# A change to a kernel

A Trainium2 kernel in raw Bass. Each change is traced through the code before it is run; then its result is given, and at the end why.

## The inputs

From the reference program:

~~~python
D_MODEL = 1024
BATCH = 1
SEQ = 2048
DEPTH = 1
GDN_HEADS = 4
GDN_DK = 128
GDN_DV = 128
CONV_K = 4
CHUNK = 64
ATTN_HEADS = 8
ATTN_DH = 64
DILATED_PAIRS = ((128, 1), (512, 4), (2048, 16))
QBLK = 128
NUM_BUCKETS = 32
REL_MAX_DIST = 2048
N_GROUPS = 4
EXPERTS_PER_GROUP = 8
N_EXPERTS = N_GROUPS * EXPERTS_PER_GROUP
TOP_K = 2
D_EXPERT = 256
MOE_BLK = 128
EPS = 1e-6
NEG_INF = -1e30
GDN_QK_W = GDN_HEADS * GDN_DK
GDN_V_W = GDN_HEADS * GDN_DV
ATTN_W = ATTN_HEADS * ATTN_DH
MIX_W = GDN_V_W + ATTN_W
GDN_CONV_W = 2 * GDN_QK_W + GDN_V_W
IN_COLS = GDN_CONV_W + GDN_V_W + 2 * GDN_HEADS + 3 * ATTN_W
kernel_name = "hybrid_gdn_dilated_attn_hmoe_block"
_drawn_inputs = setup_inputs
def setup_inputs(seed: int = 0) -> dict:
    key = jax.random.key(seed)
    ks = jax.random.split(key, 22)
    f32 = jnp.float32
    D = D_MODEL
    def nrm(k, shape, scale):
        return jax.random.normal(k, shape, f32) * scale
    dt = jnp.exp(jax.random.uniform(ks[8], (DEPTH, GDN_HEADS), f32, math.log(1e-3), math.log(1e-1)))
    return {
        "x": nrm(ks[0], (BATCH, SEQ, D), 1.0),
        "c": nrm(ks[1], (BATCH, D), 1.0),
        "w_ada": nrm(ks[2], (DEPTH, D, 6 * D), 0.5 * D ** -0.5),
        "b_ada": nrm(ks[3], (DEPTH, 6 * D), 0.02),
        "norm_mix": 1.0 + nrm(ks[4], (DEPTH, D), 0.02),
        "w_in": nrm(ks[5], (DEPTH, D, IN_COLS), D ** -0.5),
        "w_conv": nrm(ks[6], (DEPTH, CONV_K, GDN_CONV_W), CONV_K ** -0.5),
        "a_log": jnp.log(jax.random.uniform(ks[7], (DEPTH, GDN_HEADS), f32, 1.0, 16.0)),
        "dt_bias": dt + jnp.log(-jnp.expm1(-dt)),
        "gdn_norm": 1.0 + nrm(ks[9], (DEPTH, GDN_DV), 0.02),
        "attn_norm": 1.0 + nrm(ks[10], (DEPTH, ATTN_W), 0.02),
        "w_out": nrm(ks[11], (DEPTH, MIX_W, D), MIX_W ** -0.5),
        "rel_bias": nrm(ks[12], (NUM_BUCKETS, ATTN_HEADS), 0.5),
        "norm_ffn": 1.0 + nrm(ks[13], (DEPTH, D), 0.02),
        "w_router_group": nrm(ks[14], (DEPTH, D, N_GROUPS), D ** -0.5),
        "w_router_expert": nrm(ks[15], (DEPTH, D, N_EXPERTS), D ** -0.5),
        "w_gate": nrm(ks[16], (DEPTH, N_EXPERTS, D, D_EXPERT), D ** -0.5),
        "w_up": nrm(ks[17], (DEPTH, N_EXPERTS, D, D_EXPERT), D ** -0.5),
        "w_down": nrm(ks[18], (DEPTH, N_EXPERTS, D_EXPERT, D), D_EXPERT ** -0.5),
        "norm_final": 1.0 + nrm(ks[19], (D,), 0.02),
    }
def setup_inputs(seed=0):
    import zlib
    import numpy as np
    out = dict(_drawn_inputs(seed))
    spreads = {}
    factors = {'norm_mix': 3.374,
     'gdn_norm': 4.375,
     'attn_norm': 3.958,
     'norm_ffn': 2.683,
     'norm_final': 2.801}
    for name, (base, spread) in spreads.items():
        noise = np.random.default_rng([zlib.crc32(name.encode()), seed]).standard_normal(out[name].shape)
        drawn = base * np.exp(spread * noise) if base else spread * noise
        out[name] = __import__('jax').numpy.asarray(drawn.astype(out[name].dtype))
    for name, factor in factors.items():
        out[name] = (out[name] * factor).astype(out[name].dtype)
    return out
~~~

## The kernel

This version passes the check below. Parts that the changes do not touch are left out, as marked.

~~~python
import concourse.bass as bass
from concourse import mybir
from contextlib import ExitStack, contextmanager
F32 = mybir.dt.float32
I32 = mybir.dt.int32
U32 = mybir.dt.uint32
ALU = mybir.AluOpType
ACT = mybir.ActivationFunctionType
AX = mybir.AxisListType
P = 128
T = 2048
NT = T // P
D = 1024
KD = D // P
EPS = 1e-6
# ... lines 16 to 21 left out
AH = 8
DH = 64
AW = AH * DH
BR = ((1, 16), (4, 4), (16, 1))
NB = len(BR)
# ... lines 27 to 31 left out
UN = 4
# ... lines 33 to 35 left out
SB = 32
# ... lines 37 to 50 left out
WGU = KD * 2 * DE
WD = DE // P * D
def bucket_constants():
# ... lines 54 to 70 left out
    for n, (dil, _) in enumerate(BR):
# ... lines 72 to 80 left out
class Chain:
    def __init__(self, eng, sem):
        self.eng, self.sem, self.base, self.n = eng, sem, 0, 0
    def __call__(self, ins):
        self.n += 1
        ins.then_inc(self.sem, 1)
        self.eng.wait_ge(self.sem, self.base + self.n)
    @contextmanager
    def loop(self, times, per):
        start, self.n = self.base + self.n, 0
        with self.eng.Fori(0, times) as i:
            self.base = i * per + start
            yield i
            assert self.n == per, (self.n, per)
        self.base, self.n = start + times * per, 0
class Signal:
    def __init__(self, sem, step, credit):
        self.inc, self.step, self.credit = (sem, step), step, credit
    def n(self, n):
        return self.inc[0], n * self.step + self.credit * self.step
class Room:
    def __init__(self, nc, tag):
        self.nc, self.tag, self.ctx, self.all, self.sem_list = nc, tag, ExitStack(), [], []
    def __enter__(self):
        return self
    def __exit__(self, *a):
        self.ctx.close()
        if self.sem_list:
            self.nc.clear_and_free_semaphores(self.sem_list)
            self.nc.all_engine_barrier()
    def sb(self, name, shape, dt=F32):
        return self.ctx.enter_context(self.nc.sbuf_tensor(f"{self.tag}_{name}", shape, dt))
    def plain(self, name):
        self.sem_list.append(self.nc.alloc_semaphore(name=f"{self.tag}_{name}"))
        return self.sem_list[-1]
    def sig(self, name, step=1, credit=1):
        s = Signal(self.plain(name), step, credit)
        if credit:
            self.all.append(s)
        return s
    def sigs(self, name, n=2, step=1, credit=1):
        return [self.sig(f"{name}{k}", step, credit) for k in range(n)]
    def block(self):
        for s in self.all:
            self.nc.sync.sem_inc(s.inc[0], s.step * s.credit)
        return self.nc.Block()
def row_bc(ap, n, offset=0):
    return bass.AP(ap.tensor, ap.offset + offset, [[0, P], [1, n]])
# ... lines 129 to 134 left out
def condition_and_project(nc, m, a):
    HALVES = 2
    KH = KD // HALVES
    NW, NX = 3, 3
# ... lines 139 to 144 left out
    with Room(nc, "cp") as R:
# ... lines 146 to 156 left out
        junk = R.sb("junk", [P, D])
        eps = R.sb("eps", [P, 1])
        ss = R.sb("ss", [P, NX])
        ps = m.ps
        S = R.sigs
# ... lines 162 to 164 left out
        w_in, bb_in, x_in = S("w_in", NW, 16), S("bb_in", 2, 16), S("x_in", NX, 16)
        z_out, v_out = S("z_out", 2, 16), S("v_out", 2, 16)
        eps_set, w_used, acc_ready, sum_done, mod_ready, gain_ready = (R.sig(n) for n in ("eps_set", "w_used", "acc_ready", "sum_done", "mod_ready", "gain_ready"))
        std_ready, xg_ready, h_ready, tr_done, ht_ready = (R.sig(n) for n in ("std_ready", "xg_ready", "h_ready", "tr_done", "ht_ready"))
        a_done, b_done, c_done, za_ready, zb_ready, vb_ready, vc_ready, ba_ready = (R.sig(n) for n in ("a_done", "b_done", "c_done", "za_ready", "zb_ready", "vb_ready", "vc_ready", "ba_ready"))
        dve_self, act_self = R.plain("dve_self"), R.plain("act_self")
        gain, shift, gain2 = m.mod[:, D:2 * D], m.mod[:, 0:D], m.mod[:, 4 * D:5 * D]
# ... lines 172 to 177 left out
        with R.block() as block:
            @block.sync
            def _(sp):
# ... lines 181 to 188 left out
                def load_bias(n):
                    if n >= 2:
                        sp.wait_ge(*mod_ready.n(n - 1))
                    sp.dma_start(bb[:, n % 2, :], row_bc(a["b_ada"], BANK, n * BANK)).then_inc(*bb_in[n % 2].inc)
                def load_x(t):
                    if t >= NX:
                        sp.wait_ge(*xg_ready.n(t - NX + 1))
                    sp.dma_start(x[:, t % NX, :], a["x"][t]).then_inc(*x_in[t % NX].inc)
# ... lines 197 to 211 left out
                sp.dma_start(nrm[:, :], row_bc(a["norm_mix"], D)).then_inc(*nrm_in.inc)
# ... lines 213 to 223 left out
                sp.dma_start(nrm[:, :], row_bc(a["norm_ffn"], D)).then_inc(*nrm_in.inc)
# ... lines 225 to 239 left out
            @block.tensor
            def _(pe):
# ... lines 242 to 282 left out
            @block.scalar
            def _(act):
                link = Chain(act, act_self)
                def squares(t):
                    b = t % NX
                    act.wait_ge(*x_in[b].n(t // NX + 1))
                    if t >= NX:
                        act.wait_ge(*xg_ready.n(t - NX + 1))
                    link(nc.scalar.activation(junk[:, :], x[:, b, :], ACT.Square, accum_out=ss[:, b:b + 1]))
                    nc.scalar.activation(ss[:, b:b + 1], ss[:, b:b + 1], ACT.Sqrt, bias=eps[:, :], scale=1.0 / D).then_inc(*std_ready.inc)
# ... lines 293 to 296 left out
                act.wait_ge(*eps_set.n(1))
# ... lines 298 to 313 left out
            @block.vector
            def _(dve):
                link = Chain(dve, dve_self)
                V = nc.vector
                def weigh(n):
# ... lines 319 to 333 left out
                    if half == HALVES - 1 or n < HALVES * FIRST:
                        dve.sem_inc(*acc_ready.inc)
# ... lines 336 to 339 left out
                def make_h(t):
                    b, c = t % 2, t % NX
                    dve.wait_ge(*std_ready.n(t + 1))
                    link(V.reciprocal(ss[:, c:c + 1], ss[:, c:c + 1]))
                    dve.wait_ge(*x_in[c].n(t // NX + 1))
                    if t >= 2:
                        dve.wait_ge(*tr_done.n(t - 1))
                    V.scalar_tensor_tensor(h[:, b, :], x[:, c, :], ss[:, c:c + 1], gain, ALU.mult, ALU.mult).then_inc(*xg_ready.inc)
                    dve.wait_ge(*xg_ready.n(t + 1))
                    V.tensor_tensor(h[:, b, :], h[:, b, :], shift, ALU.add).then_inc(*h_ready.inc)
                V.memset(eps[:, :], EPS).then_inc(*eps_set.inc)
# ... lines 351 to 359 left out
                V.scalar_tensor_tensor(gain, gain, 1.0, nrm[:, :], ALU.add, ALU.mult).then_inc(*gain_ready.inc)
# ... lines 361 to 381 left out
def project_channels(nc, m, a):
# ... lines 383 to 392 left out
    with Room(nc, "pc") as R:
# ... lines 394 to 409 left out
        junk = late[:, SB * SB:2 * SB * SB].rearrange("p (b n) -> p b n", b=2)
# ... lines 411 to 426 left out
        S = R.sigs
# ... lines 428 to 442 left out
        dve_self, act_self, pool_self = R.plain("dve_self"), R.plain("act_self"), R.plain("pool_self")
# ... lines 444 to 467 left out
        with R.block() as block:
            @block.sync
            def _(sp):
# ... lines 471 to 589 left out
            @block.gpsimd
            def _(pool):
# ... lines 592 to 601 left out
                link = Chain(pool, pool_self)
# ... lines 603 to 634 left out
            @block.tensor
            def _(pe):
# ... lines 637 to 740 left out
            @block.scalar
            def _(act):
                link = Chain(act, act_self)
# ... lines 744 to 763 left out
                def decay(c):
# ... lines 765 to 769 left out
                    nc.scalar.activation(d1[:, b, :], d1[:, b, :], ACT.Exp, scale=-1.0).then_inc(*dec_ready.inc)
                    nc.scalar.activation(d2[:, b, :], d2[:, b, :], ACT.Exp).then_inc(*dec_ready.inc)
                def squares(c, n, bank, first, done, ready):
                    act.wait_ge(*done.n(c + 1))
                    act.wait_ge(*ready.n(c))
                    for h in range(GH):
                        ins = nc.scalar.activation(junk[:, n, hs(h)], ps[:, bank, hs(h)], ACT.Square, accum_out=m.ssq[:, c, first + h:first + h + 1])
# ... lines 777 to 783 left out
                act.dma_start(al[:, :], row_bc(a["a_log"], GH)).then_inc(*small_in.inc)
                act.dma_start(dtb[:, :], row_bc(a["dt_bias"], GH)).then_inc(*small_in.inc)
# ... lines 786 to 790 left out
                link(nc.scalar.activation(t[:, 0, :, :], t[:, 0, :, :], ACT.Exp, scale=-1.0))
                nc.scalar.activation(t[:, 1, :, :], t[:, 0, :, :], ACT.Ln, bias=1.0).then_inc(*sp_ready.inc)
# ... lines 793 to 818 left out
            @block.vector
            def _(dve):
                link = Chain(dve, dve_self)
# ... lines 822 to 927 left out
                def decayed_products(c):
# ... lines 929 to 933 left out
                    link(V.tensor_scalar(rk2[:, c, :], m.ssq[:, c, GH:], EPS, None, ALU.add))
# ... lines 935 to 988 left out
def deltanet(nc, m, a):
    with Room(nc, "gd") as R:
# ... lines 991 to 1000 left out
        gain = R.sb("gain", [P, P])
        eps = R.sb("eps", [P, 1])
        ps = m.ps
        Y, ZZ, ZT, KS, U, DS, O = 0, 1, 2, 3, 4, 5, 6
        S = R.sigs
        gain_in, later_in, zeroed, eps_set = R.sig("gain_in", 16), R.sig("later_in", 16), R.sig("zeroed"), R.sig("eps_set")
# ... lines 1007 to 1009 left out
        o_done, o_ready, osq_ready, std_ready, rstd_ready, y_out_ready = (R.sig(n) for n in ("o_done", "o_ready", "osq_ready", "std_ready", "rstd_ready", "y_out_ready"))
        nstd_ready, nrm_ready, vk_ready = R.sig("nstd_ready"), R.sig("nrm_ready"), R.sig("vk_ready")
        nrm = R.sb("nrm", [P, NT, 2 * GH])
        bias = m.bias[:, :].rearrange("p (n h k) -> p n h k", n=NB, h=AH)
        bias_in = R.sig("bias_in", 16)
        pool_self, dve_self = R.plain("pool_self"), R.plain("dve_self")
# ... lines 1016 to 1025 left out
        with R.block() as block:
            @block.sync
            def _(sp):
# ... lines 1029 to 1066 left out
                sp.dma_start(gain[:, :], row_bc(a["gdn_norm"], P)).then_inc(*gain_in.inc)
# ... lines 1068 to 1087 left out
            @block.gpsimd
            def _(pool):
                link = Chain(pool, pool_self)
                nc.gpsimd.memset(dz[1][:, :], 0.0).then_inc(*zeroed.inc)
                nc.gpsimd.memset(dzt[1][:, :], 0.0).then_inc(*zeroed.inc)
                pool.wait_ge(*gain_in.n(1))
                pool.wait_ge(*nrm_ready.n(1))
                def scaled_v(c):
                    b = c % 2
                    pool.wait_ge(*vb_in[b].n(c // 2 + 1))
                    nc.gpsimd.tensor_tensor(h4(vb[:, b, :]), h4(vb[:, b, :]), nrm[:, c, GH:].unsqueeze(2).to_broadcast([P, GH, P]), ALU.mult).then_inc(*vk_ready.inc)
                scaled_v(0)
                for c in range(NT):
                    b = c % 2
                    if c + 1 < NT:
                        scaled_v(c + 1)
                    pool.wait_ge(*o_ready.n(c + 1))
                    link(nc.gpsimd.tensor_tensor(h4(o[:, b, :]), h4(o[:, b, :]), gain[:, :].unsqueeze(1).to_broadcast([P, GH, P]), ALU.mult))
                    pool.wait_ge(*z_in[b].n(c // 2 + 1))
                    link(nc.gpsimd.tensor_tensor(o[:, b, :], o[:, b, :], z[:, b, :], ALU.mult))
                    pool.wait_ge(*rstd_ready.n(c + 1))
                    nc.gpsimd.tensor_tensor(h4(o[:, b, :]), h4(o[:, b, :]), st[:, b, :].unsqueeze(2).to_broadcast([P, GH, P]), ALU.mult).then_inc(*y_out_ready.inc)
            @block.tensor
            def _(pe):
# ... lines 1112 to 1147 left out
                def outputs(c):
# ... lines 1149 to 1155 left out
                    if c >= 2:
                        pe.wait_ge(*o_ready.n(c - 1))
# ... lines 1158 to 1175 left out
            @block.scalar
            def _(act):
                act.wait_ge(*eps_set.n(1))
                nc.scalar.activation(nrm[:, :, :], m.ssq[:, :, :], ACT.Sqrt, bias=eps[:, :]).then_inc(*nstd_ready.inc)
                act.wait_ge(*nrm_ready.n(2))
                for c in range(NT):
                    b = c % 2
                    if c in (4, 7, 10):
                        n = (c - 4) // 3
                        src = bass.AP(m.bias_d.tensor, n * AH * P * BIAS_W + P - 1, [[BIAS_W - 1, P], [P * BIAS_W, AH], [1, 2 * P]])
                        act.dma_start(bias[:, n, :, :], src).then_inc(*bias_in.inc)
                    act.wait_ge(*u_done.n(c + 1))
                    if c >= 2:
                        act.wait_ge(*ds_done.n(c - 1))
                        act.wait_ge(*o_done.n(c - 1))
                    nc.scalar.copy(u[:, b, :], ps[:, U, :]).then_inc(*u_ready.inc)
                    act.wait_ge(*o_done.n(c + 1))
                    if c >= 2:
                        act.wait_ge(*y_out_ready.n(c - 1))
                    act.wait_ge(*out[b].n(c // 2))
                    for h in range(GH):
                        ins = nc.scalar.activation(o2[:, hs(h)], ps[:, O + b, hs(h)], ACT.Square, scale=nrm[:, c, h:h + 1], accum_out=st[:, b, h:h + 1])
                    ins.then_inc(*osq_ready.inc)
                    nc.scalar.copy(o[:, b, :], ps[:, O + b, :]).then_inc(*o_ready.inc)
                    act.wait_ge(*osq_ready.n(c + 1))
                    nc.scalar.activation(st[:, b, :], st[:, b, :], ACT.Sqrt, bias=eps[:, :], scale=1.0 / P).then_inc(*std_ready.inc)
                act.wait_ge(*bias_in.n(NB))
            @block.vector
            def _(dve):
                nc.vector.memset(eps[:, :], EPS).then_inc(*eps_set.inc)
                nc.vector.memset(state[:, 0, :], 0.0).then_inc(*s_ready.inc)
                link = Chain(dve, dve_self)
# ... lines 1208 to 1264 left out
def attention(nc, m, a):
# ... lines 1266 to 1289 left out
    def numbers(unit):
        (u0, _, _, types, _), i, j = unit
# ... lines 1292 to 1294 left out
    def place(unit):
        (_, branch, _, _, first), i, j = unit
        return branch, BR[branch][0], first(i, j)
    with Room(nc, "at") as R:
        qk = m.qk
        bias = m.bias[:, :].rearrange("p (n h k) -> p n h k", n=NB, h=AH)
# ... lines 1301 to 1309 left out
        v_in, out = R.sigs("v_in", 2, 16), R.sigs("out", 2, 16)
        q_ready, k_ready, o_ready = R.sigs("q_ready"), R.sigs("k_ready"), R.sigs("o_ready")
        s_done, s_read, max_ready, p_ready = R.sigs("s_done", credit=3), R.sigs("s_read"), R.sigs("max_ready"), R.sigs("p_ready")
        pt_done, pt_ready, pv_done = R.sigs("pt_done", credit=2), R.sigs("pt_ready"), R.sigs("pv_done", credit=3)
        with R.block() as block:
            @block.sync
            def _(sp):
                for unit, prev in units(sp):
                    if unit:
                        b, n, n2 = numbers(unit)
                        branch, dil, first = place(unit)
                        sp.wait_ge(*pv_done[1].n(n2 - 2))
                        if first_key(unit) == 0:
                            src = bass.AP(m.v_d.tensor, (first - P * dil) * AW, [[dil * AW, P], [P * dil * AW, 2], [1, AW]])
                            sp.dma_start(v[:, b, :, :], src).then_inc(*v_in[b].inc)
                        else:
                            src = bass.AP(m.v_d.tensor, first * AW, [[dil * AW, P], [1, AW]])
                            sp.dma_start(v[:, b, 1, :], src).then_inc(*v_in[b].inc)
                    if not unit:
                        for b in range(2):
                            sp.wait_ge(*out[b].n(UNITS // 2 - 1))
                            sp.dma_start(m.my[:, b, 0:GW], m.y_d[b]).then_inc(*tile_in.inc)
                            sp.dma_start(m.mo[:, b, :, :], m.o_d[:, b, :, :].rearrange("n p w -> p n w")).then_inc(*tile_in.inc)
                    if prev:
                        b, n, n2 = numbers(prev)
                        branch, dil, first = place(prev)
                        OW = AW + 2 * AH
                        sp.wait_ge(*o_ready[b].n(n + 1))
                        dst = bass.AP(m.o_d.tensor, branch * T * OW + first * OW, [[dil * OW, P], [1, OW]])
                        sp.dma_start(dst, o[:, b, :]).then_inc(*out[b].inc)
                for b in range(2):
                    sp.wait_ge(*out[b].n(UNITS // 2))
                sp.wait_ge(*tile_in.n(4))
            @block.gpsimd
            def _(pool):
                for unit, prev in units(pool):
                    if unit:
                        b, n, n2 = numbers(unit)
                        lo = first_key(unit)
                        branch, dil, first = place(unit)
                        pool.wait_ge(*s_done[1].n(n2 - 2))
                        nc.gpsimd.tensor_copy(qb[:, b, :, :], qk[:, 0:STEPS, bass.DynSlice(first, P, step=dil)]).then_inc(*q_ready[b].inc)
                        nc.gpsimd.tensor_copy(kb[:, b, :, lo:], qk[:, STEPS:, bass.DynSlice(first - (P - lo) * dil, 2 * P - lo, step=dil)]).then_inc(*k_ready[b].inc)
            @block.tensor
            def _(pe):
# ... lines 1355 to 1374 left out
                def sums(unit, s):
                    b, n, n2 = numbers(unit)
                    e, c = s % 2, n2 + s // 2
                    if s == 0:
                        pe.wait_ge(*v_in[b].n(n + 1))
                        pe.wait_ge(*o_ready[b].n(n))
# ... lines 1381 to 1400 left out
            @block.vector
            def _(dve):
                for unit, prev in units(dve):
                    if unit:
                        b, n, n2 = numbers(unit)
                        lo = first_key(unit)
                        for s in range(STEPS):
                            e, c = s % 2, n2 + s // 2
                            dve.wait_ge(*s_done[e].n(c + 1))
                            dve.wait_ge(*pt_done[e].n(c - 1))
                            nc.vector.scalar_tensor_tensor(p[:, s, :, lo:], ps[:, 2 * e:2 * e + 2, lo:2 * P], DH ** -0.5, bias[:, unit[0][1], 2 * s:2 * s + 2, lo:], ALU.mult, ALU.add).then_inc(*s_read[e].inc)
                            dve.wait_ge(*s_read[e].n(c + 1))
                            nc.vector.tensor_reduce(low[:, b, 2 * s:2 * s + 2], p[:, s, :, lo:], AX.X, ALU.max, negate=True).then_inc(*max_ready[e].inc)
                    if prev:
                        b, n, n2 = numbers(prev)
                        dve.wait_ge(*pv_done[1].n(n2 + 2))
                        dve.wait_ge(*p_ready[1].n(n2 + 2))
                        dve.wait_ge(*out[b].n(n))
                        nc.vector.tensor_copy(o[:, b, AW:], low[:, b, :])
                        nc.vector.tensor_copy(o[:, b, 0:AW], ps[:, 6 + b, :]).then_inc(*o_ready[b].inc)
            @block.scalar
            def _(act):
# ... lines 1423 to 1430 left out
                act.dma_start(m.gain[:, :], row_bc(a["attn_norm"], AW)).then_inc(*later_in.inc)
                act.dma_start(m.wr[:, :, :], a["w_router"]).then_inc(*later_in.inc)
                act.dma_start(m.w_out[:, :, :], a["w_out"]).then_inc(*later_in.inc)
                for unit, prev in units(act):
                    for s in range(STEPS):
# ... lines 1436 to 1439 left out
                        if unit:
# ... lines 1441 to 1443 left out
                            for h in range(2):
                                at = 2 * s + h
                                ins = nc.scalar.activation(p[:, s, h, lo:], p[:, s, h, lo:], ACT.Exp, bias=low[:, b, at:at + 1], accum_out=low[:, b, at + AH:at + AH + 1])
# ... lines 1447 to 1454 left out
def mix_and_route(nc, m, a):
# ... lines 1456 to 1459 left out
    with Room(nc, "mo") as R:
        w, wr, gain = m.w_out, m.wr, m.gain
        eps = R.sb("eps", [P, 1])
        y, o = m.my, m.mo
        x, h, ht = (m.bias[:, n * 2 * D:(n + 1) * 2 * D].rearrange("p (b n) -> p b n", b=2) for n in range(3))
# ... lines 1465 to 1469 left out
        ss = R.sb("ss", [P, 2, 2])
        yt = R.sb("yt", [P, 2, KD, P])
        junk = R.sb("junk", [P, D])
# ... lines 1473 to 1500 left out
        S = R.sigs
        eps_set = R.sig("eps_set")
        tile_in, x_in = S("tile_in", 2, 16), S("x_in", 2, 16)
        diff_ready, exp_ready, sum_ready, sq_ready, y_ready = S("diff_ready"), S("exp_ready"), S("sum_ready"), S("sq_ready"), S("y_ready")
# ... lines 1505 to 1513 left out
        seen, seen_sp, slot_out, lists_in = R.plain("seen"), R.plain("seen_sp"), R.plain("slot_out"), R.plain("lists_in")
        dve_self, act_self = R.plain("dve_self"), R.plain("act_self")
# ... lines 1516 to 1540 left out
        with R.block() as block:
            @block.sync
            def _(sp):
# ... lines 1544 to 1548 left out
                def load_x(t, b, q):
                    sp.wait_ge(*x2_out[b].n(q))
                    sp.sem_inc(seen_sp, 1)
                    sp.wait_ge(*h_ready[b].n(q))
                    sp.dma_start(x[:, b, :], one(a["x"], t)).then_inc(*x_in[b].inc)
# ... lines 1554 to 1559 left out
                sp.dma_start(m.acc_d[NT], zero[:, :]).then_inc(*zero_out.inc)
# ... lines 1561 to 1568 left out
                for e in range(NWB):
                    sp.dma_start(m.big[:, e * WGU:(e + 1) * WGU].rearrange("p (k n) -> p k n", k=KD), one(a["w_gate_up"], first[e])).then_inc(*first_in.inc)
# ... lines 1571 to 1575 left out
            @block.gpsimd
            def _(pool):
                flat = m.list_d.rearrange("r s x -> (r s) x")
                with pool.Fori(0, PAIRS) as q:
                    pool.wait_ge(*pos_ready.n(q + 1))
                    pool.sem_inc(seen, 1)
                    for n in range(2):
                        for t in range(2):
                            pool.indirect_dma_start(out=flat, out_offset=bass.IndirectOffsetOnAxis(ap=dest[:, n, t:t + 1].bitcast(U32), axis=0),
                                                    in_=slots[:, n, t, :], in_offset=None).then_inc(slot_out, 16)
                    pool.wait_ge(slot_out, q * 64 + 64)
                    pool.sem_inc(*scattered.inc)
                pool.wait_ge(*row_ready.n(1))
                pool.sem_inc(seen, 1)
                for n in range(UN):
                    pool.indirect_dma_start(out=lists[:, n * HB:(n + 1) * HB, :].rearrange("p s x -> p (s x)"), out_offset=None, in_=m.list_d.rearrange("r (n s) x -> (r n) (s x)", n=UN),
                                            in_offset=bass.IndirectOffsetOnAxis(ap=coli[:, n:n + 1].bitcast(U32), axis=0)).then_inc(lists_in, 16)
                pool.wait_ge(lists_in, UN * 16)
                pool.sem_inc(*lists_ready.inc)
                for b in range(2):
                    pool.wait_ge(*h_out[b].n(NT // 2))
                pool.wait_ge(*zero_out.n(2))
                pool.wait_ge(*slots_ready.n(1))
                for b in range(2):
                    pool.indirect_dma_start(out=m.xg[:, b, :], out_offset=None, in_=m.h_d.rearrange("t p n -> (t p) n"),
                                            in_offset=bass.IndirectOffsetOnAxis(ap=m.slot_tok[:, b:b + 1].bitcast(U32), axis=0)).then_inc(m.xg_in[b], 16)
            @block.tensor
            def _(pe):
# ... lines 1604 to 1687 left out
            @block.vector
            def _(dve):
                link = Chain(dve, dve_self)
                V = nc.vector
                V.memset(eps[:, :], EPS).then_inc(*eps_set.inc)
# ... lines 1693 to 1711 left out
                def normed(b, q):
                    dve.wait_ge(*sq_ready[b].n(q + 1))
                    link(V.reciprocal(ss[:, b, 0:1], ss[:, b, 0:1]))
                    V.scalar_tensor_tensor(y[:, b, GW:2 * GW], o[:, b, 0, 0:AW], ss[:, b, 0:1], gain[:, :], ALU.mult, ALU.mult).then_inc(*y_ready[b].inc)
# ... lines 1716 to 1718 left out
                def add_out(b, q):
# ... lines 1720 to 1722 left out
                    dve.wait_ge(*x_in[b].n(q + 1))
                    gated(b, 0, 2).then_inc(*x2_ready[b].inc)
                def router_in(b, q):
                    dve.wait_ge(*x2_ready[b].n(q + 1))
                    dve.wait_ge(*xsq_ready[b].n(q + 1))
                    link(V.reciprocal(ss[:, b, 1:2], ss[:, b, 1:2]))
                    link(V.scalar_tensor_tensor(h[:, b, :], x[:, b, :], ss[:, b, 1:2], gain2, ALU.mult, ALU.mult))
# ... lines 1730 to 1781 left out
                table = m.big[:, 0:NE * NE].rearrange("p (i j) -> p i j", i=NE)
# ... lines 1783 to 1845 left out
                dve.wait_ge(*x_in[1].n(q + 1))
# ... lines 1847 to 1898 left out
            @block.scalar
            def _(act):
                link = Chain(act, act_self)
                act.wait_ge(*eps_set.n(1))
# ... lines 1903 to 1908 left out
                def squares(b, q):
                    act.wait_ge(*sum_ready[b].n(q + 1))
                    link(nc.scalar.activation(junk[:, 0:AW], o[:, b, 0, 0:AW], ACT.Square, accum_out=ss[:, b, 0:1]))
                    nc.scalar.activation(ss[:, b, 0:1], ss[:, b, 0:1], ACT.Sqrt, bias=eps[:, :], scale=1.0 / AW).then_inc(*sq_ready[b].inc)
# ... lines 1913 to 1929 left out
                def x2_squares(b, q):
                    act.wait_ge(*x2_ready[b].n(q + 1))
                    link(nc.scalar.activation(junk[:, :], x[:, b, :], ACT.Square, accum_out=ss[:, b, 1:2]))
                    nc.scalar.activation(ss[:, b, 1:2], ss[:, b, 1:2], ACT.Sqrt, bias=eps[:, :], scale=1.0 / D).then_inc(*xsq_ready[b].inc)
                def store_x2(t, b):
                    act.dma_start(one(m.acc_d, t), x[:, b, :]).then_inc(*x2_out[b].inc)
# ... lines 1936 to 1985 left out
def experts(nc, m, a):
    with Room(nc, "ex") as R:
        idx, to = R.sb("idx", [P, 2], I32), R.sb("to", [P, 2], I32)
        xg = m.xg
        xt = m.bias[:, 0:D].rearrange("p (k n) -> p k n", k=KD)
        sg, hid, hidt = (m.bias[:, D + n * DE:D + (n + 1) * DE] for n in range(3))
        hidt = hidt.rearrange("p (k n) -> p k n", k=DE // P)
        wgu, wd = m.big, m.wd
        wgu2 = R.sb("wgu2", [P, UN - 1, WGU])
        spare = D + 3 * DE
        wd2 = [[m.mod[:, 2 * D:3 * D], m.mod[:, 3 * D:4 * D]], [m.mod[:, 4 * D:5 * D], m.cst[:, C_UI:C_UI + D]],
               [m.bias[:, spare:spare + D], m.bias[:, spare + D:spare + 2 * D]]]
        y = m.mod[:, 0:2 * D].rearrange("p (b n) -> p b n", b=2)
        zero = y[:, 1, :]
        ps = m.ps
        S = R.sigs
        idx_ready, xg_in, seen = S("idx_ready"), m.xg_in, R.plain("seen")
        added, zero_set, seen_sp = R.sig("added"), R.sig("zero_set"), R.plain("seen_sp")
        wgu_in, wd_in = [R.sig(f"wgu_in{b}", 16, 2) for b in range(NWB)], [R.sig(f"wd_in{b}", 16, 2) for b in range(NWB)]
        gu_half = R.sig("gu_half")
        gu_done, y_done = R.sig("gu_done"), R.sig("y_done")
        xt_done, xt_ready, sg_ready, hid_ready = S("xt_done"), S("xt_ready"), S("sg_ready"), S("hid_ready")
        ht_done, ht_ready, y_ready, out = S("ht_done"), S("ht_ready"), S("y_ready"), [R.plain("out0"), R.plain("out1")]
# ... lines 2009 to 2014 stand in the diff
            with eng.Fori(0, NBLK // 2 - 1) as i:
                with eng.If(i < pairs):
                    yield i * 2 + 1, 1, i, False, False
                    yield i * 2 + 2, 0, i + 1, False, False
            yield pairs * 2 + 1, 1, pairs, False, True
        def started(eng, t):
            return eng.value_load(m.by_block[0:1, 0, bass.ds(t, 1)], min_val=1, max_val=NE)
        def at(eng, t, u):
            return eng.value_load(m.by_block[0:1, 1 + u, bass.ds(t, 1)], min_val=0, max_val=NWB - 1)
        def loads_of(b, experts):
            return ((experts + (NWB - 1 - b)) >> 2) - 1
        with R.block() as block:
            @block.sync
            def _(sp):
                def expert(e):
                    return sp.value_load(m.order[0:1, bass.ds(e, 1)], min_val=0, max_val=NE - 1)
                def free(e):
                    return sp.value_load(m.by_expert[0:1, bass.ds(e, 1)], min_val=0, max_val=NBLK)
                def load_gate_up(e, b, blocks_done):
                    sp.wait_ge(*gu_done.n(blocks_done))
                    sp.sem_inc(seen_sp, 1)
                    sp.dma_start(wgu[:, b * WGU:(b + 1) * WGU].rearrange("p (k n) -> p k n", k=KD), one(a["w_gate_up"], expert(e))).then_inc(*wgu_in[b].inc)
                def load_down(e, b, blocks_done):
                    sp.wait_ge(*y_done.n(blocks_done))
                    sp.sem_inc(seen_sp, 1)
                    sp.dma_start(wd[:, b * WD:(b + 1) * WD].rearrange("p (k n) -> p k n", k=DE // P), one(a["w_down"], expert(e))).then_inc(*wd_in[b].inc)
                def load_next(e, b):
                    last = free(e - 1)
                    load_gate_up(e, b, free(e))
                    load_down(e - 1, (b - 1) % NWB, last)
                load_gate_up(NWB, 0, free(NWB))
                with sp.Fori(0, NE // NWB - 2) as i:
                    for b in range(NWB):
                        load_next(NWB * i + (NWB + 1 + b), (b + 1) % NWB)
# ... lines 2049 to 2054 stand in the diff
                sums = m.acc_d.rearrange("t p n -> (t p) n")
                def gather(b, q):
                    pool.wait_ge(*xt_done[b].n(q))
                    pool.sem_inc(seen, 1)
                    pool.wait_ge(*idx_ready[b].n(q))
                    pool.sem_inc(seen, 1)
                    pool.indirect_dma_start(out=xg[:, b, :], out_offset=None, in_=rows,
                                            in_offset=bass.IndirectOffsetOnAxis(ap=idx[:, b:b + 1].bitcast(U32), axis=0)).then_inc(xg_in[b], 16)
                def add_y(b, q):
                    pool.wait_ge(out[1 - b], q * 16 + 16)
                    pool.sem_inc(*added.inc)
                    pool.wait_ge(*y_ready[b].n(q + 1))
                    pool.sem_inc(seen, 1)
                    pool.indirect_dma_start(out=sums, out_offset=bass.IndirectOffsetOnAxis(ap=to[:, b:b + 1].bitcast(U32), axis=0),
                                            in_=y[:, b, :], in_offset=None, compute_op=ALU.add).then_inc(out[b], 16)
                pool.wait_ge(*zero_set.n(1))
                pool.indirect_dma_start(out=sums, out_offset=bass.IndirectOffsetOnAxis(ap=m.slot_tok[:, NBLK:NBLK + 1].bitcast(U32), axis=0),
                                        in_=zero[:, :], in_offset=None, compute_op=ALU.add).then_inc(out[1], 16)
                for t, b, q, head, tail in blocks(pool):
                    if not tail:
                        gather(b, q + 1)
                    if not head:
# ... lines 2077 to 2082 stand in the diff
            def _(pe):
                def turn_x(b, q):
                    pe.wait_ge(xg_in[b], q * 16 + 16)
                    b1, q1 = before(b, q)
                    pe.wait_ge(*xt_ready[b1].n(q1 + 1))
                    for k in range(KD):
                        last = nc.tensor.transpose(ps[:, k // 4, (k % 4) * P:(k % 4 + 1) * P], xg[:, b, k * P:(k + 1) * P], m.ident)
                    last.then_inc(*xt_done[b].inc)
                def gate_up(t, b, q, slot):
                    pe.wait_ge(*xt_ready[b].n(q + 1))
                    pe.wait_ge(*hid_ready[b].n(q))
                    for k in range(KD):
                        if k % (KD // 2) == 0:
                            pe.wait_ge(*gu_by_act.n(t * 2 + (1 + k // (KD // 2))))
                            pe.wait_ge(*gu_by_dve.n(t * 2 + (1 + k // (KD // 2))))
                        nc.tensor.matmul(ps[0:HB, 2 + b, :], xt[:, k, 0:HB], wgu[:, bass.ds(slot * WGU + k * 2 * DE, 2 * DE)], start=(k == 0), stop=(k == KD - 1))
                        for u in range(1, UN):
                            last = nc.tensor.matmul(ps[u * HB:(u + 1) * HB, 2 + b, :], xt[:, k, u * HB:(u + 1) * HB], wgu2[:, u - 1, k * 2 * DE:(k + 1) * 2 * DE], start=(k == 0), stop=(k == KD - 1))
# ... lines 2101 to 2117 left out
                for t, b, q, head, tail in blocks(pe):
# ... lines 2119 to 2125 left out
                    pe.wait_ge(*hid_ready[b].n(q + 1))
# ... lines 2127 to 2134 left out
            @block.scalar
            def _(act):
# ... lines 2137 to 2142 left out
                def copy_gate_up(t, h, weights):
# ... lines 2144 to 2150 left out
                    nc.scalar.copy(wgu2[:, 0, h * half:(h + 1) * half], wgu[:, bass.ds(weights[1] * WGU + h * half, half)]).then_inc(*gu_by_act.inc)
# ... lines 2152 to 2163 left out
                for t, b, q, head, tail in blocks(act):
                    if b:
                        weights = weights_of(t)
                    if not tail:
                        next_weights = weights_of(t + 1)
                        copy_gate_up(t + 1, 0, next_weights)
                    act.wait_ge(*gu_done.n(t + 1))
                    b1, q1 = before(b, q)
                    act.wait_ge(*hid_ready[b1].n(q1 + 1))
                    nc.scalar.activation(sg[:, :], ps[:, 2 + b, 0:DE], ACT.Silu).then_inc(*sg_ready[b].inc)
                    if not tail:
                        take_x(t + 1, *after(b, q))
                        copy_gate_up(t + 1, 1, next_weights)
                    act.wait_ge(*ht_done[b].n(q + 1))
                    act.wait_ge(*y_done.n(t))
                    nc.scalar.copy(hidt[:, :, :].rearrange("p k n -> p (k n)"), ps[:, 4, 0:DE]).then_inc(*ht_ready[b].inc)
# ... lines 2180 to 2188 stand in the diff
                    nc.vector.tensor_copy(to[:, b:b + 1], m.slot_tok[:, bass.ds(t, 1)])
                    nc.vector.scalar_tensor_tensor(y[:, b, :], ps[:, 6:8, :].rearrange("p n w -> p (n w)"), m.slot_gate[:, bass.ds(t, 1)], gate, ALU.mult, ALU.mult).then_inc(*y_ready[b].inc)
                def take_idx(t, b):
                    nc.vector.tensor_copy(idx[:, b:b + 1], m.slot_tok[:, bass.ds(t, 1)]).then_inc(*idx_ready[b].inc)
                def weights_of(t):
                    return started(dve, t), at(dve, t, 2), at(dve, t, 3)
                def copy_gate_up(t, h, weights):
                    half = WGU // 2
                    if h:
                        dve.wait_ge(*gu_done.n(t))
                    else:
                        for b in range(NWB):
                            dve.wait_ge(*wgu_in[b].n(loads_of(b, weights[0])))
                        dve.wait_ge(*gu_half.n(t))
                    for u in (2, 3):
                        ins = nc.vector.tensor_copy(wgu2[:, u - 1, h * half:(h + 1) * half], wgu[:, bass.ds(weights[u - 1] * WGU + h * half, half)])
                    ins.then_inc(*gu_by_dve.inc)
                def copy_down(t, weights):
# ... lines 2207 to 2209 left out
                    nc.vector.tensor_copy(m.bias[:, spare:spare + WD], wd[:, bass.ds(weights[2] * WD, WD)]).then_inc(*d_by_dve.inc)
# ... lines 2211 to 2213 left out
                for t, b, q, head, tail in blocks(dve):
                    if b:
                        weights = weights_of(t)
                    if not tail:
                        next_weights = weights_of(t + 1)
                        copy_gate_up(t + 1, 0, next_weights)
                    dve.wait_ge(*gu_done.n(t + 1))
                    dve.wait_ge(*sg_ready[b].n(q + 1))
                    b1, q1 = before(b, q)
                    dve.wait_ge(*ht_done[b1].n(q1 + 1))
                    nc.vector.tensor_tensor(hid[:, :], sg[:, :], ps[:, 2 + b, DE:], ALU.mult).then_inc(*hid_ready[b].inc)
                    if not tail:
                        copy_gate_up(t + 1, 1, next_weights)
                        dve.wait_ge(xg_in[b], q * 16 + 16)
                        take_idx(t + 2, b)
                    if not head:
                        take_y(t - 1, *before(b, q))
# ... lines 2231 to 2293 stand in the diff
    m.out = out
    with ExitStack() as ctx:
        def sb(name, shape, dt=F32):
            return ctx.enter_context(nc.sbuf_tensor(name, shape, dt))
        def dram(name, shape, dt=F32):
            return nc.dram_tensor(name, shape, dt, kind="Internal").ap()
        m.cst = sb("cst", [P, C_END])
        m.mod = sb("mod", [P, 6 * D])
        m.ba = sb("ba", [P, NT * 8])
        m.g = sb("g", [P, NT, GH])
        m.gsum = sb("gsum", [P, NT * GH])
        m.beta, m.nbe = sb("beta", [P, NT * GH]), sb("nbe", [P, NT * GH])
        m.ssq = sb("ssq", [P, NT, 2 * GH])
        m.kdec, m.sdec = sb("kdec", [P, NT * GH]), sb("sdec", [P, NT * GH])
        m.order = m.kdec[:, 0:NE].bitcast(I32)
# ... lines 2309 to 2321 left out
        m.h_d, m.acc_d = dram("h_d", [NT + 1, P, D]), dram("acc_d", [NT + 1, P, D])
# ... lines 2323 to 2327 left out
        m.big = big = sb("big", [P, NT * D])
        m.ht = big[:, :].rearrange("p (k n) -> p k n", k=KD)
        m.qk = big[:, :].rearrange("p (c n) -> p c n", n=T)
        m.first = [m.mod[:, k * GW:(k + 1) * GW] for k in range(4)]
        with nc.sbuf_tensor("w_chan", [P, KD, P], F32) as m.w_chan:
            for phase in PHASES[:2]:
                phase(nc, m, a)
        m.bias = sb("bias", [P, NB * AH * 2 * P])
        deltanet(nc, m, a)
        m.w_out = ctx.enter_context(nc.sbuf_tensor("w_out", [P, KD, D], F32))
        m.wd = m.w_out[:, :, :].rearrange("p k n -> p (k n)")
        m.xg = m.bias[:, 4 * D:6 * D].rearrange("p (b n) -> p b n", b=2)
        with ExitStack() as held:
            m.my = m.mod[:, 0:2 * D].rearrange("p (b n) -> p b n", b=2)
            m.gain = held.enter_context(nc.sbuf_tensor("gain", [P, AW], F32))
            m.wr = held.enter_context(nc.sbuf_tensor("wr", [P, KD, NG + NE], F32))
            m.mo = held.enter_context(nc.sbuf_tensor("mo", [P, 2, NB, AW + 2 * AH], F32))
            for phase in PHASES[3:5]:
                phase(nc, m, a)
        for phase in PHASES[5:]:
            phase(nc, m, a)
def kernel(**inputs):
# ... lines 2350 to 2363 left out
    arrays = {
# ... lines 2365 to 2368 left out
        "norm_mix": x["norm_mix"], "norm_ffn": x["norm_ffn"], "norm_final": x["norm_final"],
# ... lines 2370 to 2387 left out
~~~

## The check

Each version is built for the chip and then run in the instruction-level simulator with its race detector on. The run must end, and the outputs must be finite and agree with the reference within bounds. A version can fail by a data race, a semaphore race, a deadlock, NaN or inf, wrong values, a read of memory that it has not written, or a refusal by the build. The simulator fills memory that was never written with NaN and refuses most reads of bytes that still belong to an earlier tile.

## Change 1, to the kernel above

~~~diff
--- before.py
+++ after.py
@@ -2009,6 +2009,13 @@
         R.sem_list.extend(m.xg_in)
         gu_by_act, gu_by_dve, d_by_act, d_by_dve = (R.sig(n, 1, 0) for n in ("gu_by_act", "gu_by_dve", "d_by_act", "d_by_dve"))
         gate = m.mod[:, 5 * D:6 * D]
+        last_x = m.big[:, :].rearrange("p (t n) -> p t n", n=D)
+        last_gain, junk = wgu2[:, 0, 0:D], wgu2[:, 1, 0:D]
+        ss, eps = R.sb("ss", [P, NT]), R.sb("eps", [P, 1])
+        eps_set, weights_free, all_added = (R.sig(n, 1, 0) for n in ("eps_set", "weights_free", "all_added"))
+        gain_in, last_in, last_out = (R.sig(n, 16, 0) for n in ("gain_in", "last_in", "last_out"))
+        sq_ready, o_ready = (R.sig(n, 1, 0) for n in ("sq_ready", "o_ready"))
+        dve_self, act_self = R.plain("dve_self"), R.plain("act_self")
         def blocks(eng):
             pairs = eng.value_load(m.pairs[0:1, 0:1], min_val=1, max_val=NBLK // 2 - 1)
             yield 0, 0, 0, True, False
@@ -2049,6 +2056,15 @@
                 for e in range(NE - NWB + 1, NE):
                     load_next(e, e % NWB)
                 load_down(NE - 1, NWB - 1, free(NE - 1))
+                sp.wait_ge(*weights_free.n(1))
+                sp.dma_start(last_gain, row_bc(a["norm_final"], D)).then_inc(*gain_in.inc)
+                sp.wait_ge(*all_added.n(1))
+                for t in range(NT):
+                    sp.dma_start(last_x[:, t, :], m.acc_d[t]).then_inc(*last_in.inc)
+                for t in range(NT):
+                    sp.wait_ge(*o_ready.n(t + 1))
+                    sp.dma_start(m.out[t], last_x[:, t, :]).then_inc(*last_out.inc)
+                sp.wait_ge(*last_out.n(NT))
             @block.gpsimd
             def _(pool):
                 rows = m.h_d.rearrange("t p n -> (t p) n")
@@ -2077,6 +2093,7 @@
                         add_y(*before(b, q))
                 add_y(1, q)
                 pool.wait_ge(out[1], q * 16 + 32)
+                pool.sem_inc(*all_added.inc)
                 pool.wait_ge(xg_in[0], q * 16 + 32)
                 pool.sem_inc(seen, 1)
             @block.tensor
@@ -2180,9 +2197,17 @@
                     copy_down(t, weights)
                     if not tail:
                         weights = next_weights
+                link = Chain(act, act_self)
+                act.wait_ge(*eps_set.n(1))
+                act.wait_ge(*weights_free.n(1))
+                for t in range(NT):
+                    act.wait_ge(*last_in.n(t + 1))
+                    link(nc.scalar.activation(junk, last_x[:, t, :], ACT.Square, accum_out=ss[:, t:t + 1]))
+                    nc.scalar.activation(ss[:, t:t + 1], ss[:, t:t + 1], ACT.Sqrt, bias=eps[:, :], scale=1.0 / D).then_inc(*sq_ready.inc)
             @block.vector
             def _(dve):
                 nc.vector.memset(zero[:, :], 0.0).then_inc(*zero_set.inc)
+                nc.vector.memset(eps[:, :], EPS).then_inc(*eps_set.inc)
                 def take_y(t, b, q):
                     dve.wait_ge(*y_done.n(t + 1))
                     dve.wait_ge(*added.n(t))
@@ -2231,63 +2256,19 @@
                     copy_down(t, weights)
                     if not tail:
                         weights = next_weights
+                dve.wait_ge(*hid_ready[1].n(q + 1))
+                dve.sem_inc(*weights_free.inc)
                 take_y(t, 1, q)
-def finish(nc, m, a):
-    NBUF = 4
-    with Room(nc, "fi") as R:
-        x = R.sb("x", [P, NBUF, D])
-        gain = R.sb("gain", [P, D])
-        o = R.sb("o", [P, NBUF, D])
-        junk = R.sb("junk", [P, D])
-        ss = R.sb("ss", [P, NT])
-        eps = R.sb("eps", [P, 1])
-        gain_in, eps_set = R.sig("gain_in", 16), R.sig("eps_set")
-        x_in, out = R.sigs("x_in", NBUF, 16), R.sigs("out", NBUF, 16)
-        sq_ready, o_ready = R.sig("sq_ready"), R.sig("o_ready")
-        dve_self, act_self = R.plain("dve_self"), R.plain("act_self")
-        with R.block() as block:
-            @block.sync
-            def _(sp):
-                def load(t):
-                    if t >= NBUF:
-                        sp.wait_ge(*o_ready.n(t - NBUF + 1))
-                    sp.dma_start(x[:, t % NBUF, :], m.acc_d[t]).then_inc(*x_in[t % NBUF].inc)
-                load(0)
-                load(1)
-                sp.dma_start(gain[:, :], row_bc(a["norm_final"], D)).then_inc(*gain_in.inc)
-                for t in range(2, NBUF):
-                    load(t)
-                for t in range(NT):
-                    sp.wait_ge(*o_ready.n(t + 1))
-                    sp.dma_start(m.out[t], o[:, t % NBUF, :]).then_inc(*out[t % NBUF].inc)
-                    if t + NBUF < NT:
-                        load(t + NBUF)
-                for b in range(NBUF):
-                    sp.wait_ge(*out[b].n(NT // NBUF))
-            @block.scalar
-            def _(act):
-                link = Chain(act, act_self)
-                act.wait_ge(*eps_set.n(1))
-                for t in range(NT):
-                    b = t % NBUF
-                    act.wait_ge(*x_in[b].n(t // NBUF + 1))
-                    link(nc.scalar.activation(junk[:, :], x[:, b, :], ACT.Square, accum_out=ss[:, t:t + 1]))
-                    nc.scalar.activation(ss[:, t:t + 1], ss[:, t:t + 1], ACT.Sqrt, bias=eps[:, :], scale=1.0 / D).then_inc(*sq_ready.inc)
-            @block.vector
-            def _(dve):
                 link = Chain(dve, dve_self)
-                nc.vector.memset(eps[:, :], EPS).then_inc(*eps_set.inc)
                 dve.wait_ge(*gain_in.n(1))
                 for t in range(NT):
-                    b = t % NBUF
                     dve.wait_ge(*sq_ready.n(t + 1))
                     link(nc.vector.reciprocal(ss[:, t:t + 1], ss[:, t:t + 1]))
-                    dve.wait_ge(*x_in[b].n(t // NBUF + 1))
-                    dve.wait_ge(*out[b].n(t // NBUF))
-                    nc.vector.scalar_tensor_tensor(o[:, b, :], x[:, b, :], ss[:, t:t + 1], gain[:, :], ALU.mult, ALU.mult).then_inc(*o_ready.inc)
+                    dve.wait_ge(*last_in.n(t + 1))
+                    nc.vector.scalar_tensor_tensor(last_x[:, t, :], last_x[:, t, :], ss[:, t:t + 1], last_gain, ALU.mult, ALU.mult).then_inc(*o_ready.inc)
 class Shared:
     pass
-PHASES = (condition_and_project, project_channels, deltanet, attention, mix_and_route, experts, finish)
+PHASES = (condition_and_project, project_channels, deltanet, attention, mix_and_route, experts)
 def block_kernel(nc, a, out):
     m = Shared()
     m.NCH = NCONV + 2 * AW // P
~~~

### Trace

1. The diff, hunk by hunk.
 - Names in `experts`: `last_x` is all of `m.big` as [P, 16, 1024]. `last_gain` and `junk` are the first D columns of `wgu2[:, 0]` and `wgu2[:, 1]`. `ss` and `eps` are new, with nine credit-0 signals and two plain semaphores.
 - `sync`: waits `weights_free`, loads the gain, waits `all_added`, issues 16 loads that all increment `last_in`, then 16 stores that increment `last_out`.
 - `gpsimd`: `pool.sem_inc(*all_added.inc)` after the last scatter wait.
 - `scalar`: squares and square roots at the end, gated by `last_in.n(t + 1)`.
 - `vector`: `eps` memset; a wait on `hid_ready[1]` and an increment of `weights_free`; then the scaling in place in `last_x`.
 - The `finish` phase goes, with its four-slot `x`, `o`, `x_in` and `out`, and its entry in `PHASES`.

2. Shapes and space. `m.big` is `[P, NT * D]`, 16 × 1024 = 16384 columns, so `last_x` covers it exactly, with `t` from 0 to 15. WGU = 8 × 2 × 256 = 4096, so the D-wide views fit in each `wgu2` row. The new tensors are 16 and 1 floats per partition. The `fi` room is removed. Growth is small and no sum is needed.

3. Operand legality. `activation(junk, last_x[:, t, :], ACT.Square, accum_out=...)` has SBUF operands of [P, 1024]. `scalar_tensor_tensor` takes two SBUF inputs, both starting at partition 0, and a [P, 1] scalar. The output is exactly the first input, element for element, and the form is no wider than the removed one. These are allowed.

4. Does anyone still use `wgu2` when `last_gain` and `junk` are written? The matmuls of the last block read it. `dve.wait_ge(*hid_ready[1].n(q + 1))` stands before `dve.sem_inc(*weights_free.inc)`. The last `hid_ready` comes from a vector product issued after `dve.wait_ge(*gu_done.n(t + 1))`, so the last gate-up matmuls are complete. The copies into `wgu2` precede those matmuls through `gu_by_act` and `gu_by_dve`. SP and ACT both wait `weights_free.n(1)` = 1. Closed.

5. `eps`: the memset increments `eps_set` from 0 to 1 and ACT waits for 1 before `bias=eps[:, :]`. It is one increment and one value, hence sound.

6. Is `acc_d` final before the loads? `add_y` waits `out[1 - b]`, so the even scatter finishes before the odd one starts. After the last `add_y(1, q)`, Pool waits `out[1]` for `q * 16 + 32`: 16 from the initial zero add plus q + 1 adds of 16. Only then does `all_added` rise. The loads of `m.acc_d[t]` come after `sp.wait_ge(*all_added.n(1))`. Nothing is missing here.

7. Is `m.big` free? The last add needs the last `y_ready`, hence the last `y_done` and the last gate-up, so the PE reads and the copies out of `wgu` for every block are over. Whether every weight load into `wgu` has landed depends on `started` at the last block and on lines left out; `loads_of` waits count only the loads for started experts. That question stays open and carries little weight.

8. Now the loads themselves:
 `for t in range(NT): sp.dma_start(last_x[:, t, :], m.acc_d[t]).then_inc(*last_in.inc)`
 No wait stands between them, so 16 DMAs may be in flight on one semaphore. `last_in` is `R.sig(n, 16, 0)`: step 16, credit 0, one semaphore for all tiles.
 The consumers: ACT waits `last_in.n(t + 1)`, that is 16 for t = 0, 144 for t = 8, 256 for t = 15. DVE waits the same values.

9. Can the wait for 16 be met by increments of other DMAs? The Trainium skill's DMA page says that the engines a DMA uses each post their own +1, that completion is not FIFO per issuing queue, and that two DMAs in flight on one semaphore let an earlier threshold pass before the earlier DMA has landed. With 128 partitions each load runs on 16 engines. Suppose 15 engines finished load 0 and one of those also finished load 1: the value is 15 + 1 = 16, while the sixteenth share of load 0 is absent. ACT then squares a tile that still holds 8 partitions of old weights.
 For t = 8 the value 144 can likewise include increments from loads 9 to 15. Only t = 15, at 256, needs every load. Fifteen of the sixteen waits are therefore satisfiable by different increments.

10. Does some other wait restore order? ACT's other waits are on its own chain, `eps_set` and `weights_free`; none concerns a load. DVE waits `sq_ready.n(t + 1)`, which follows the same unsound ACT wait, and again `last_in.n(t + 1)`. SP issues all 16 loads before its first `o_ready` wait. So nothing staggers them. The removed `finish` had `x_in[t % NBUF]`, one semaphore per slot, and reloaded a slot only after `o_ready.n(t - NBUF + 1)`, so each slot semaphore had one load in flight. That protection went with the block.

11. `last_out` gets 16 stores but is waited only at `n(NT)` = 256, the total, which needs all of them. `gain_in` has one DMA. Those two are sound.

12. In-place scaling and stores: the store of tile t waits `o_ready.n(t + 1)`, and each tile has its own columns, so no reuse conflict occurs. `ss[:, t]` passes ACT chain, `sq_ready`, DVE chain, in order. No deadlock: SP's `weights_free` and `all_added` come from DVE and Pool, neither of which needs the new SP work first; DVE signals and runs `take_y` before waiting `gain_in`.

13. Weighing. The shared `last_in` with intermediate thresholds is present on every schedule as a wait that different increments can meet, and a detector for semaphore races should name it at the first such wait. The same flaw also leaves a data access unordered, but the semaphore form is the direct statement of it. The possible unlanded weight load of step 7 ranks well below. The forecast is a semaphore race on `last_in`.

Verdict before the run: it fails with a semaphore race (chance of passing: 8 in 100).

### Result

The version failed with a semaphore race.

~~~text
SemaphoreRace: Activation (I-14782) waits for semaphore $143 ex_last_in >= 16, which can be met by SP (I-13169) (incremented it to 16) and also by SP (I-13177) (incremented it to 144): on hardware the wait may pass after either.
~~~

## Trying a fix

Steps 8 and 9 found it. Activation's wait for `last_in` >= 16 is `last_in.n(1)` for tile 0; SP's increments to 16 and to 144 are those of loads 0 and 8. Each load needs its own semaphore, which keeps all 16 loads in flight.

~~~diff
--- before.py
+++ after.py
@@ -2014,5 +2014,6 @@
         ss, eps = R.sb("ss", [P, NT]), R.sb("eps", [P, 1])
         eps_set, weights_free, all_added = (R.sig(n, 1, 0) for n in ("eps_set", "weights_free", "all_added"))
-        gain_in, last_in, last_out = (R.sig(n, 16, 0) for n in ("gain_in", "last_in", "last_out"))
+        gain_in, last_out = (R.sig(n, 16, 0) for n in ("gain_in", "last_out"))
+        last_in = S("last_in", NT, 16, 0)
         sq_ready, o_ready = (R.sig(n, 1, 0) for n in ("sq_ready", "o_ready"))
         dve_self, act_self = R.plain("dve_self"), R.plain("act_self")
@@ -2061,5 +2062,5 @@
                 sp.wait_ge(*all_added.n(1))
                 for t in range(NT):
-                    sp.dma_start(last_x[:, t, :], m.acc_d[t]).then_inc(*last_in.inc)
+                    sp.dma_start(last_x[:, t, :], m.acc_d[t]).then_inc(*last_in[t].inc)
                 for t in range(NT):
                     sp.wait_ge(*o_ready.n(t + 1))
@@ -2202,5 +2203,5 @@
                 act.wait_ge(*weights_free.n(1))
                 for t in range(NT):
-                    act.wait_ge(*last_in.n(t + 1))
+                    act.wait_ge(*last_in[t].n(1))
                     link(nc.scalar.activation(junk, last_x[:, t, :], ACT.Square, accum_out=ss[:, t:t + 1]))
                     nc.scalar.activation(ss[:, t:t + 1], ss[:, t:t + 1], ACT.Sqrt, bias=eps[:, :], scale=1.0 / D).then_inc(*sq_ready.inc)
@@ -2265,5 +2266,5 @@
                     dve.wait_ge(*sq_ready.n(t + 1))
                     link(nc.vector.reciprocal(ss[:, t:t + 1], ss[:, t:t + 1]))
-                    dve.wait_ge(*last_in.n(t + 1))
+                    dve.wait_ge(*last_in[t].n(1))
                     nc.vector.scalar_tensor_tensor(last_x[:, t, :], last_x[:, t, :], ss[:, t:t + 1], last_gain, ALU.mult, ALU.mult).then_inc(*o_ready.inc)
 class Shared:
~~~

Each `last_in[t]` receives 16 from one load only, so both waits for 16 mean that tile t has landed. The patch adds 15 semaphores; with the old one numbered 143, the 256 of the core should suffice. At 32 started experts `loads_of` gives 7 for each slot, all 28 loads into `wgu`, so reuse of `m.big` looks ordered. Left-out lines and a second hidden fault remain the modest risk. Chance of passing: 88 in 100.

The patched version passed the check.

The pass is on the simulator only; the patched version was not run on a chip. The patch cures the fault. All sixteen loads stay in flight and no order or part of the change is given up. The code shows no second place to mend, since `last_out` is awaited only at its total.

## Why change 1 failed

The rule comes from the message and from the Trainium skill's DMA page: a threshold below the full total of DMAs in flight on one semaphore does not tell which of them has landed. Before the change, `x_in[t % NBUF]` and the wait on `o_ready` before a reload left one load in flight on each semaphore. By that page a chip could be harmed too: ACT could square a tile of which some partitions still hold old bytes.

The trace in hindsight. The forecast was right, and steps 8 to 10 decided it. Step 1 is false in "nine credit-0 signals": three, three and two make eight. Step 7 left open whether every weight load into `wgu` has landed before `last_x` is written; it rested on left-out lines. The patched version keeps that arrangement and its run reported no race, which settles it for the simulated run, not for a chip.

To carry over. When a slotted load loop is flattened into many DMAs issued without waits, check whether any semaphore they share is awaited below its full total; the total, or a semaphore per load in flight, identifies a landed tile.
